# Last projection (w_out1): one half-depth column block moved into its own gemm ahead of the paired product, with the lead and the list of single tiles resized

A Trainium2 kernel in Tile, reviewed for correctness before it was run.

## The reference

~~~python
import math
import jax, jax.numpy as jnp
from jax import lax
import numpy as np
D_MODEL = 2048
BATCH = 1
SEQ = 256
DEPTH = 2
HEAD_DIM = 64
A_HEADS = 16
A_KV_HEADS = 2
A_REP = A_HEADS // A_KV_HEADS
A_WINDOW = 128
B_HEADS = 16
B_PATTERNS = ((128, 1), (512, 4), (2048, 16))
BLK = 128
NUM_BUCKETS = 32
REL_MAX_DISTANCE = 2048
N_ATTN_HEADS = A_HEADS + B_HEADS
A_WIDTH = A_HEADS * HEAD_DIM
A_KV_WIDTH = A_KV_HEADS * HEAD_DIM
B_WIDTH = B_HEADS * HEAD_DIM
EVEN_MIX = A_WIDTH + B_WIDTH
EVEN_IN = 2 * A_WIDTH + 2 * A_KV_WIDTH + 4 * B_WIDTH
C_WIDTH = 2 * D_MODEL
C_GROUPS = 16
C_GROUP_DIM = C_WIDTH // C_GROUPS
C_CHUNK = 128
C_IN = 3 * C_WIDTH
N_EVEN = (DEPTH + 1) // 2
N_ODD = DEPTH // 2
EPS = 1e-6
NEG = -1e30
SCALE = HEAD_DIM ** -0.5
kernel_name = 'hybrid_swa_dilated_sgu_trunk'
def _rms(x, g):
    xf = x.astype(jnp.float32)
    y = xf * lax.rsqrt(jnp.mean(xf * xf, axis=-1, keepdims=True) + EPS)
    return y * g.astype(jnp.float32)
def _t5_bucket(dist):
    n = np.maximum(dist, 0)
    max_exact = NUM_BUCKETS // 2
    large = max_exact + (np.log(np.maximum(n, 1) / max_exact)
                         / np.log(REL_MAX_DISTANCE / max_exact)
                         * (NUM_BUCKETS - max_exact)).astype(np.int32)
    large = np.minimum(large, NUM_BUCKETS - 1)
    return np.where(n < max_exact, n, large).astype(np.int32)
def _block_dist():
    a = np.arange(BLK)[:, None]
    b = np.arange(2 * BLK)[None, :]
    return BLK + a - b
def _rel_bias_block(table, dil):
    bucket = _t5_bucket(_block_dist() * dil)
    return table.astype(jnp.float32)[bucket].transpose(2, 0, 1)
def _band_mask(nb, max_dist):
    dist = _block_dist()
    key_idx = np.arange(nb)[:, None, None] * BLK - BLK + np.arange(2 * BLK)[None, None, :]
    return (dist >= 0)[None] & (dist <= max_dist)[None] & (key_idx >= 0)
def _blocks(x, nb):
    L = x.shape[-2]
    x = jnp.pad(x, [(0, 0)] * (x.ndim - 2) + [(0, nb * BLK - L), (0, 0)])
    return x.reshape(x.shape[:-2] + (nb, BLK, x.shape[-1]))
def _with_prev(xb):
    prev = jnp.pad(xb, [(0, 0)] * (xb.ndim - 3) + [(1, 0), (0, 0), (0, 0)])[..., :-1, :, :]
    return jnp.concatenate([prev, xb], axis=-2)
def _band_parts(q, k, v, bias, max_dist):
    L = q.shape[-2]
    nb = -(-L // BLK)
    qb = _blocks(q, nb)
    kb = _with_prev(_blocks(k, nb))
    vb = _with_prev(_blocks(v, nb))
    s = jnp.einsum('bgrnqd,bgnkd->bgrnqk', qb, kb) + bias[:, :, None]
    s = jnp.where(_band_mask(nb, max_dist), s, NEG)
    m = jnp.max(s, axis=-1)
    p = jnp.exp(s - m[..., None])
    l = jnp.sum(p, axis=-1)
    u = jnp.einsum('bgrnqk,bgnkd->bgrnqd', p, vb)
    m = m.reshape(m.shape[:-2] + (nb * BLK,))[..., :L]
    l = l.reshape(l.shape[:-2] + (nb * BLK,))[..., :L]
    u = u.reshape(u.shape[:-3] + (nb * BLK, HEAD_DIM))[..., :L, :]
    return m, l, u
def _mixer_a(q, k, v, gq, gk, sinks, table):
    Bn, S, _ = q.shape
    q = _rms(q.reshape(Bn, S, A_HEADS, HEAD_DIM), gq) * SCALE
    k = _rms(k.reshape(Bn, S, A_KV_HEADS, HEAD_DIM), gk)
    v = v.reshape(Bn, S, A_KV_HEADS, HEAD_DIM).astype(jnp.float32)
    q = q.reshape(Bn, S, A_KV_HEADS, A_REP, HEAD_DIM).transpose(0, 2, 3, 1, 4)
    k = k.transpose(0, 2, 1, 3)
    v = v.transpose(0, 2, 1, 3)
    bias = _rel_bias_block(table, 1).reshape(A_KV_HEADS, A_REP, BLK, 2 * BLK)
    m, l, u = _band_parts(q, k, v, bias, A_WINDOW - 1)
    snk = sinks.astype(jnp.float32).reshape(1, A_KV_HEADS, A_REP, 1)
    mx = jnp.maximum(m, snk)
    w = jnp.exp(m - mx)
    o = u * (w / (l * w + jnp.exp(snk - mx)))[..., None]
    return o.transpose(0, 3, 1, 2, 4).reshape(Bn, S, A_WIDTH)
def _mixer_b(q, k, v, gq, gk, table):
    Bn, S, _ = q.shape
    q = (_rms(q.reshape(Bn, S, B_HEADS, HEAD_DIM), gq) * SCALE).transpose(0, 2, 1, 3)
    k = _rms(k.reshape(Bn, S, B_HEADS, HEAD_DIM), gk).transpose(0, 2, 1, 3)
    v = v.reshape(Bn, S, B_HEADS, HEAD_DIM).astype(jnp.float32).transpose(0, 2, 1, 3)
    ms, ls, us = [], [], []
    for window, dil in B_PATTERNS:
        L = S // dil
        def strided(t):
            return t.reshape(Bn, B_HEADS, L, dil, HEAD_DIM).transpose(0, 1, 3, 2, 4).reshape(Bn, B_HEADS * dil, L, HEAD_DIM)
        bias = jnp.repeat(_rel_bias_block(table, dil), dil, axis=0)[:, None]
        m, l, u = _band_parts(strided(q)[:, :, None], strided(k), strided(v), bias, window // dil)
        ms.append(m.reshape(Bn, B_HEADS, dil, L).transpose(0, 1, 3, 2).reshape(Bn, B_HEADS, S))
        ls.append(l.reshape(Bn, B_HEADS, dil, L).transpose(0, 1, 3, 2).reshape(Bn, B_HEADS, S))
        us.append(u.reshape(Bn, B_HEADS, dil, L, HEAD_DIM).transpose(0, 1, 3, 2, 4).reshape(Bn, B_HEADS, S, HEAD_DIM))
    m_all = jnp.stack(ms)
    mx = jnp.max(m_all, axis=0)
    w = jnp.exp(m_all - mx)
    num = jnp.sum(w[..., None] * jnp.stack(us), axis=0)
    den = jnp.sum(w * jnp.stack(ls), axis=0)
    o = num / den[..., None]
    return o.transpose(0, 2, 1, 3).reshape(Bn, S, B_WIDTH)
def _even_layer(x, ln_g, w_in, qk_g, sinks, w_out, rel_bias):
    h = _rms(x, ln_g).astype(x.dtype)
    z = h @ w_in
    cuts = np.cumsum([A_WIDTH, A_KV_WIDTH, A_KV_WIDTH, A_WIDTH, B_WIDTH, B_WIDTH, B_WIDTH]).tolist()
    qa, ka, va, ga, qb, kb, vb, gb = jnp.split(z, cuts, axis=-1)
    ya = _mixer_a(qa, ka, va, qk_g[0], qk_g[1], sinks, rel_bias[:, :A_HEADS])
    yb = _mixer_b(qb, kb, vb, qk_g[2], qk_g[3], rel_bias[:, A_HEADS:])
    y = jnp.concatenate([ya * jax.nn.silu(ga.astype(jnp.float32)),
                         yb * jax.nn.silu(gb.astype(jnp.float32))], axis=-1)
    return x + y.astype(x.dtype) @ w_out
def _odd_layer(x, ln_g, w_in, v_g, w_s, b_s, w_out):
    Bn, S, _ = x.shape
    h = _rms(x, ln_g).astype(x.dtype)
    z = h @ w_in
    uv = jax.nn.gelu(z[..., :2 * C_WIDTH].astype(jnp.float32), approximate=False)
    gate = jax.nn.silu(z[..., 2 * C_WIDTH:].astype(jnp.float32))
    u, v = uv[..., :C_WIDTH], uv[..., C_WIDTH:]
    v = _rms(v, v_g).reshape(Bn, S // C_CHUNK, C_CHUNK, C_GROUPS, C_GROUP_DIM)
    ws = w_s.astype(jnp.float32) * np.tril(np.ones((C_CHUNK, C_CHUNK), np.float32))
    s = jnp.einsum('gts,bnsgc->bntgc', ws, v) + b_s.astype(jnp.float32).T[:, :, None]
    y = u * s.reshape(Bn, S, C_WIDTH) * gate
    return x + y.astype(x.dtype) @ w_out
def setup_inputs(seed: int = 0) -> dict:
    key = jax.random.key(seed)
    ks = jax.random.split(key, 14)
    f32 = jnp.float32
    nrm = lambda k, shape, sc: jax.random.normal(k, shape, f32) * sc
    return {
        'x': nrm(ks[0], (BATCH, SEQ, D_MODEL), 1.0),
        'ev_ln_g': 1.0 + nrm(ks[1], (N_EVEN, D_MODEL), 0.01),
        'ev_w_in': nrm(ks[2], (N_EVEN, D_MODEL, EVEN_IN), D_MODEL ** -0.5),
        'ev_qk_g': 1.0 + nrm(ks[3], (N_EVEN, 4, HEAD_DIM), 0.01),
        'ev_sinks': nrm(ks[4], (N_EVEN, A_HEADS), 1.0),
        'ev_w_out': nrm(ks[5], (N_EVEN, EVEN_MIX, D_MODEL), EVEN_MIX ** -0.5),
        'od_ln_g': 1.0 + nrm(ks[6], (N_ODD, D_MODEL), 0.01),
        'od_w_in': nrm(ks[7], (N_ODD, D_MODEL, C_IN), D_MODEL ** -0.5),
        'od_v_g': 1.0 + nrm(ks[8], (N_ODD, C_WIDTH), 0.01),
        'od_w_s': nrm(ks[9], (N_ODD, C_GROUPS, C_CHUNK, C_CHUNK), C_CHUNK ** -0.5),
        'od_b_s': 1.0 + nrm(ks[10], (N_ODD, C_GROUPS, C_CHUNK), 0.01),
        'od_w_out': nrm(ks[11], (N_ODD, C_WIDTH, D_MODEL), C_WIDTH ** -0.5),
        'rel_bias': nrm(ks[12], (NUM_BUCKETS, N_ATTN_HEADS), 0.2),
    }
def reference(x, ev_ln_g, ev_w_in, ev_qk_g, ev_sinks, ev_w_out, od_ln_g, od_w_in,
              od_v_g, od_w_s, od_b_s, od_w_out, rel_bias):
    for i in range(DEPTH):
        j = i // 2
        if i % 2 == 0:
            x = _even_layer(x, ev_ln_g[j], ev_w_in[j], ev_qk_g[j], ev_sinks[j], ev_w_out[j], rel_bias)
        else:
            x = _odd_layer(x, od_ln_g[j], od_w_in[j], od_v_g[j], od_w_s[j], od_b_s[j], od_w_out[j])
    return x
_first_inputs = setup_inputs
def setup_inputs(seed=0):
    import zlib
    import numpy as np
    out = dict(_first_inputs(seed))
    spreads = {}
    factors = {'ev_ln_g': 8.0,
     'ev_qk_g': 8.0,
     'ev_sinks': 7.087,
     'od_ln_g': 8.0,
     'od_v_g': 8.0,
     'od_b_s': 8.0}
    for name, (base, spread) in spreads.items():
        noise = np.random.default_rng([zlib.crc32(name.encode()), seed]).standard_normal(out[name].shape)
        drawn = base * np.exp(spread * noise) if base else spread * noise
        out[name] = __import__('jax').numpy.asarray(drawn.astype(out[name].dtype))
    for name, factor in factors.items():
        out[name] = (out[name] * factor).astype(out[name].dtype)
    return out
_drawn_inputs = setup_inputs
def setup_inputs(seed=0):
    import zlib
    import numpy as np
    out = dict(_drawn_inputs(seed))
    spreads = {}
    factors = {'ev_sinks': 4.726, 'od_ln_g': 3.608, 'od_v_g': 8.0, 'od_b_s': 7.08}
    for name, (base, spread) in spreads.items():
        noise = np.random.default_rng([zlib.crc32(name.encode()), seed]).standard_normal(out[name].shape)
        drawn = base * np.exp(spread * noise) if base else spread * noise
        out[name] = __import__('jax').numpy.asarray(drawn.astype(out[name].dtype))
    for name, factor in factors.items():
        out[name] = (out[name] * factor).astype(out[name].dtype)
    return out
~~~

## The kernel before

This version deadlocked:

~~~text
DeadlockException: Deadlock detected!
Tile t1615_8033 (needed by I-8034, InstMatmult from kernel.py::463) is waiting for a slot of tag 'b6' of pool 'ps' (bufs=1); all of that tag's slots are held by x1606_7993.
Tile wraw1711_8471 (needed by I-8472, InstDMACopy from kernel.py::70) is waiting for a slot of tag 'wraw' of pool 'wpool' (bufs=6); all of that tag's slots are held by wraw1666_8264, wraw1675_8299, wraw1681_8329, wraw1687_8359, wraw1692_8387, wraw1697_8416.
If the tiles on a line above must be live at the same time, raise bufs= for their tag or give some of them another tag.
  line 817, in kernel: with tile.TileContext(nc) as tc:
~~~

~~~python
from contextlib import ExitStack
import numpy as np
import concourse.bass as bass
import concourse.tile as tile
from concourse import mybir
from concourse._compat import with_exitstack
from concourse.masks import make_identity
F32 = mybir.dt.float32
F32R = mybir.dt.float32r
I32 = mybir.dt.int32
AF = mybir.ActivationFunctionType
ALU = mybir.AluOpType
AX = mybir.AxisListType
P = 128
S = 256
D = 2048
KT = D // P
DH = 64
EVEN_IN = 6400
CW = 4096
EPS = 1e-6
NEG = -1e30
SCALE = DH ** -0.5
NBUCKET = 32
MAXD = 2048
L1, L2, WAIT0, WQ, X0, XW = 3, 5, 20, 2, 4, 8
@with_exitstack
def trunk(ctx, tc, x, xT, ev_g, w_in0, w_kva, qk_g, sinks, w_out0, od_g, w_in1, v_g, w_sT, b_s,
          w_out1, bias, badd, tri, out):
    nc = tc.nc
    cons = ctx.enter_context(tc.tile_pool(name="cons", bufs=1))
    wpool = ctx.enter_context(tc.tile_pool(name="wpool", bufs=4))
    big = ctx.enter_context(tc.tile_pool(name="big", bufs=31))
    mid = ctx.enter_context(tc.tile_pool(name="mid", bufs=9))
    dram = ctx.enter_context(tc.tile_pool(name="dram", bufs=1, space=bass.MemoryType.DRAM))
    tiny = ctx.enter_context(tc.tile_pool(name="tiny", bufs=4))
    ps = ctx.enter_context(tc.tile_pool(name="ps", bufs=1, space=bass.MemoryType.PSUM))
    def c4(shape, name, dt=F32):
        return big.tile(shape, dt, tag="c4", name=name)
    def m2(shape, name):
        return mid.tile(shape, F32, tag="m2", name=name)
    uid = [0]
    def nm(s):
        uid[0] += 1
        return f"{s}{uid[0]}"
    banks = {"g": [0, 1, 2, 3], "s": [4, 5], "t": [6], "u": [7], "x": [5, 6], "m": [7],
             "p1": [0], "p5": [1], "p7": [2], "p6": [3], "p3": [4], "p2": [0], "p4": [3], "z": [1, 2, 4, 7]}
    turn = {}
    def psum(tag, bufs=1):
        n = turn[tag] = turn.get(tag, -1) + 1
        b = banks[tag][n % len(banks[tag])]
        return ps.tile([P, 512], F32, tag=f"b{b}", name=nm(tag))
    def rsqrt(xin, n, scale):
        a = tiny.tile([P, n], F32, tag=f"ra{n}", name=nm("ra"))
        nc.vector.tensor_scalar(a, xin, scale, EPS, op0=ALU.mult, op1=ALU.add)
        y = tiny.tile([P, n], F32, tag=f"ry{n}", name=nm("ry"))
        nc.vector.tensor_scalar(y.bitcast(I32), a.bitcast(I32), -0.5, float(0x5F3759DF),
                                op0=ALU.mult, op1=ALU.add)
        t = tiny.tile([P, n], F32, tag=f"rt{n}", name=nm("rt"))
        for _ in range(3):
            nc.vector.tensor_tensor(t, y, y, op=ALU.mult)
            nc.vector.scalar_tensor_tensor(t, t, -0.5, a, op0=ALU.mult, op1=ALU.mult)
            nc.vector.scalar_tensor_tensor(y, t, 1.5, y, op0=ALU.add, op1=ALU.mult)
        return y
    def wtile(w, kt, cw, fine=False):
        raw = wpool.tile([P, 2, 512], F32, tag="wraw", bufs=6, name=nm("wraw"))
        src = w[kt // 2].rearrange("p (k n) -> p k n", k=2)
        step = 1 if fine else 2
        for j in range(0, 2, step):
            nc.sync.dma_start(raw[:, j:j + step, :cw], src[:, j:j + step, :])
        hi = wpool.tile([P, 2, 512], F32R, tag="whi", name=nm("whi"))
        lo = wpool.tile([P, 2, 512], F32R, tag="wlo", name=nm("wlo"))
        for j in range(0, 2, step):
            js = slice(j, j + step)
            nc.scalar.copy(hi[:, js, :cw], raw[:, js, :cw])
            nc.vector.tensor_tensor(lo[:, js, :cw], raw[:, js, :cw], hi[:, js, :cw].bitcast(F32),
                                    op=ALU.subtract)
        return hi, lo
    def split(raw):
        hi = wpool.tile([P, 2, 512], F32R, tag="whi", name=nm("whi"))
        lo = wpool.tile([P, 2, 512], F32R, tag="wlo", name=nm("wlo"))
        nc.scalar.copy(hi, raw)
        nc.vector.tensor_tensor(lo, raw, hi.bitcast(F32), op=ALU.subtract)
        return hi, lo
    fillers = []
    def fill():
        while fillers:
            try:
                next(fillers[0])
                return
            except StopIteration:
                fillers.pop(0)
    def gemm(aT, nkt, w, cw, pre=None, last=None):
        tag = "z" if last else "g"
        acc = [(psum(tag), 0, 0, cw), (psum(tag), 1, 0, cw)]
        ends = {0: nkt - 1, 1: nkt - 3 if last else nkt - 1}
        for k0 in range(0, nkt, 2):
            if pre is not None:
                pre(k0)
            fine = pre is not None and k0 == 0
            whi, wlo = wtile(w, k0, cw, fine)
            if last and k0 == nkt - 2:
                last(acc.pop()[0])
                h = cw // 2
                acc += [(psum(tag), 1, 0, h), (psum(tag), 1, h, cw)]
            work = [(g, k) for g in acc for k in range(2)]
            if fine:
                work.sort(key=lambda t: t[1])
            for n, ((bank, tt, a, b), k) in enumerate(work):
                kt = k0 + k
                ah, al = aT(kt)
                sl = slice(tt * P, (tt + 1) * P)
                st, en = kt == 0, kt in (nkt - 1, ends[tt])
                if b - a < cw:
                    st = k == 0
                o = bank[:, :b - a]
                nc.tensor.matmul(o, ah[:, sl], whi[:, k, a:b], start=st, stop=False)
                nc.tensor.matmul(o, ah[:, sl], wlo[:, k, a:b], start=False, stop=False)
                nc.tensor.matmul(o, al[:, sl], whi[:, k, a:b], start=False, stop=en)
                if n % 2:
                    fill()
        return acc if last else [g[0] for g in acc]
    def quarter(aT, tt, odd):
        def get(j):
            h, l = aT(2 * j + odd)
            return h[:, tt * P:(tt + 1) * P], l[:, tt * P:(tt + 1) * P]
        return get
    def form(sT, f):
        def get(j):
            h, l = sT(j // 2)
            return h[:, f, j % 2, :], l[:, f, j % 2, :]
        return get
    def quarter_tile(w, c, k, b, name, pool=True):
        t = (c4([P, 2, 512], nm(name)) if pool else
             wpool.tile([P, 2, 512], F32, tag="wraw", bufs=6, name=nm(name)))
        eng = nc.gpsimd if pool else nc.sync
        eng.dma_start(t, w[c][b:b + 2, :, k * 512:(k + 1) * 512].rearrange("j p n -> p j n"))
        return t
    def product(bank, a, parts, s, start, stop):
        hi, lo = parts
        for r in range(2):
            ah, al = a(2 * s + r)
            nc.tensor.matmul(bank, ah, hi[:, r, :], start=start and r == 0, stop=False)
            nc.tensor.matmul(bank, ah, lo[:, r, :], start=False, stop=False)
            nc.tensor.matmul(bank, al, hi[:, r, :], start=False, stop=stop and r == 1)
        fill()
    def tiles(aT, singles):
        for w, c, kt0, nkt, take in singles:
            acc = [psum("x"), psum("x")]
            for k0 in range(kt0, kt0 + nkt, 2):
                whi, wlo = wtile(w[c], k0, 512)
                for tt in range(2):
                    for k in range(2):
                        ah, al = aT(k0 + k)
                        sl = slice(tt * P, (tt + 1) * P)
                        st, en = k0 + k == kt0, k0 + k == kt0 + nkt - 1
                        nc.tensor.matmul(acc[tt], ah[:, sl], whi[:, k, :], start=st, stop=False)
                        nc.tensor.matmul(acc[tt], ah[:, sl], wlo[:, k, :], start=False, stop=False)
                        nc.tensor.matmul(acc[tt], al[:, sl], whi[:, k, :], start=False, stop=en)
                    fill()
                last = k0 + 2 == kt0 + nkt
                if last:
                    take(c, acc)
                yield last
    def pair_first(aT, sT, w, c0, c1, blk, box):
        a = {"p1": quarter(aT, 0, 0), "p5": form(sT, 0), "p3": form(sT, 3), "p6": form(sT, 1),
             "p7": form(sT, 2)}
        bank = {}
        add = lambda o, i: nc.vector.tensor_tensor(o, o, i, op=ALU.add)
        def load(s):
            b = blk + 2 * s
            return (quarter_tile(w, c0, 0, b, "b11"), quarter_tile(w, c1, 0, b, "b12"),
                    quarter_tile(w, c1, 1, b, "b22"))
        nxt = load(0)
        yield
        for s in range(4):
            b11, b12, b22 = nxt
            box["t2"].append(b11)
            for p in ("p1", "p5", "p3", "p6", "p7"):
                if s == 0:
                    bank[p] = psum(p)
                if p == "p5":
                    add(b11, b12)
                elif p == "p6":
                    add(b11, b22)
                elif p == "p7":
                    add(b12, b22)
                raw = b22 if p == "p3" else b12 if p == "p7" else b11
                product(bank[p], a[p], split(raw), s, s == 0, s == 3)
                if s < 3 and p == "p3":
                    nxt = load(s + 1)
                if s == 3 and p == "p6":
                    p1, u2 = (m2([P, 512], nm(k)) for k in ("p1", "u2"))
                    nc.scalar.copy(p1, bank["p1"])
                    nc.vector.tensor_tensor(u2, p1, bank["p6"], op=ALU.subtract)
                    xs = m2([P, 512], nm("xs"))
                    nc.vector.tensor_tensor(xs, u2, bank["p5"], op=ALU.add)
                if s == 3 and p == "p7":
                    u3 = m2([P, 512], nm("u3"))
                    nc.vector.tensor_tensor(u3, u2, bank["p7"], op=ALU.add)
                    box["take_neg"](c1, (xs, xs), (bank["p3"], bank["p7"]))
                    box["sums"] = (p1, u3)
                yield
    def pair_rest(aT, w, c0, blk, box):
        a2, a4 = quarter(aT, 0, 1), quarter(aT, 1, 1)
        p2, p4 = psum("p2"), psum("p4")
        for s in range(4):
            t2 = box["t2"][s]
            b21 = quarter_tile(w, c0, 1, blk + 2 * s, "b21", False)
            product(p2, a2, split(b21), s, s == 0, s == 3)
            yield
            nc.vector.tensor_tensor(t2, t2, b21, op=ALU.add)
            product(p4, a4, split(t2), s, s == 0, s == 3)
            if s == 3:
                box["take2"](c0, box["sums"], (p2, p4))
            yield
    def mix(products, n, singles, m):
        done, hold = 0, 0
        for i in range(n):
            next(products)
            hold -= 1
            while done < (i + 1) * (m - 2) // n and hold <= 0:
                done += 1
                if next(singles):
                    hold = 2
        while done < m:
            done += 1
            next(singles)
    def pair_beside(aT, sT, w, c0, c1, kt0, singles, lead, n1, n2, take_neg, take2):
        box = {"t2": [], "take_neg": take_neg, "take2": take2}
        ch = tiles(aT, singles)
        at = lambda kt: aT(kt0 + kt)
        first = pair_first(at, sT, w, c0, c1, kt0 // 2, box)
        for i in range(lead):
            if i == 2:
                next(first)
            next(ch)
        mix(first, 20, ch, n1)
        mix(pair_rest(at, w, c0, kt0 // 2, box), 8, ch, n2)
        assert next(ch, None) is None
    wz = cons.tile([P, P], F32, name="wz")
    nc.vector.memset(wz, 0.0)
    wa = cons.tile([P, 1], F32, name="wa")
    nc.scalar.activation(wa, wz[:, 0:1], AF.Copy)
    warm = psum("t", 1)
    for _ in range(11):
        nc.tensor.matmul(warm[:, 0:P], wz, wz, start=True, stop=True)
    g0 = cons.tile([P, KT], F32, name="g0")
    nc.scalar.dma_start(g0, ev_g)
    ident = cons.tile([P, P], F32, name="ident")
    make_identity(nc, ident)
    hT = [None] * 4
    xTt = [None] * 4
    def load_hT(kt):
        q, r = divmod(kt, 4)
        if r == 0:
            hT[q] = (c4([P, 4, S], nm("hTh"), F32R), c4([P, 4, S], nm("hTl"), F32R))
            xTt[q] = c4([P, 4, S], nm("xT"))
        raw = xTt[q]
        nc.sync.dma_start(raw[:, r:r + 2, :],
                          xT[kt // 2].rearrange("p (k t) -> p k t", k=2))
        hi, lo = hT[q]
        for j in range(r, r + 2):
            gk = g0[:, 4 * q + j:4 * q + j + 1]
            nc.scalar.activation(hi[:, j, :], raw[:, j, :], AF.Copy, scale=gk)
            nc.vector.scalar_tensor_tensor(lo[:, j, :], raw[:, j, :], gk, hi[:, j, :].bitcast(F32),
                                           op0=ALU.mult, op1=ALU.subtract)
    def hTk(kt):
        hi, lo = hT[kt // 4]
        return hi[:, kt % 4, :], lo[:, kt % 4, :]
    ss0 = cons.tile([P, 2, 4], F32, name="ss0")
    def row_squares(tt, j):
        xp = xps.pop(0)
        nc.scalar.activation(xp, xp, AF.Square, accum_out=ss0[:, tt, j:j + 1])
    xps = []
    def load_x(tt):
        for j in range(4):
            xps.append(m2([P, 512], nm("xp")))
            nc.sync.dma_start(xps[-1], x[tt * P:(tt + 1) * P, j * 512:(j + 1) * 512])
    def row_rstd(ss, n, name):
        s2 = cons.tile([P, 2], F32, name=name + "s")
        nc.vector.tensor_reduce(s2, ss, axis=AX.X, op=ALU.add)
        r = rsqrt(s2, 2, 1.0 / n)
        keep = cons.tile([P, 2], F32, name=name)
        nc.vector.tensor_copy(keep, r)
        return keep
    def evac(acc, cw, func=AF.Copy, name="z", rs=None):
        z = c4([P, 2, 512], nm(name))
        for tt in range(2):
            nc.scalar.activation(z[:, tt, :cw], acc[tt][:, :cw], func, scale=rs[:, tt:tt + 1])
        return z
    def headnorm(z, nh):
        sq = c4([P, 2, 512], nm("sq"))
        w = nh * DH
        nc.gpsimd.tensor_tensor(sq[:, :, :w], z[:, :, :w], z[:, :, :w], op=ALU.mult)
        s = tiny.tile([P, 2 * nh], F32, tag=f"hs{nh}", name=nm("hs"))
        nc.vector.tensor_reduce(s.rearrange("p (t h) -> p t h", t=2),
                                sq[:, :, :w].rearrange("p t (h d) -> p t h d", d=DH),
                                axis=AX.X, op=ALU.add)
        r = rsqrt(s, 2 * nh, 1.0 / DH)
        return r
    def scaled(z, r, nh):
        w = nh * DH
        nc.gpsimd.tensor_tensor(
            z[:, :, :w].rearrange("p t (h d) -> p t h d", d=DH),
            z[:, :, :w].rearrange("p t (h d) -> p t h d", d=DH),
            r.rearrange("p (t h) -> p t h", t=2).unsqueeze(3).broadcast_to([P, 2, nh, DH]),
            op=ALU.mult)
    def pair_T(z, p0, n):
        tp = psum("t", 1)
        for j in range(n):
            for tt in range(2):
                nc.tensor.transpose(tp[:, j * 256 + tt * P:j * 256 + (tt + 1) * P],
                                    z[:, tt, (p0 + j) * P:(p0 + j + 1) * P], ident)
        return tp[:, :n * 256].rearrange("p (a t) -> p a t", a=n)
    def q_T(z, scale, box):
        q0 = c4([P, 4, P], nm("q0"))
        q1 = c4([P, 2, 4, P], nm("q1"), F32R)
        box.extend((q0, q1))
        for p0 in range(0, 4, 2):
            tp = pair_T(z, p0, 2)
            ps_ = slice(p0, p0 + 2)
            nc.scalar.activation(q1[:, 0, ps_, :], tp[:, :, P:2 * P], AF.Copy, scale=scale)
            nc.vector.scalar_tensor_tensor(q1[:, 1, ps_, :], tp[:, :, P:2 * P], scale,
                                           q1[:, 0, ps_, :].bitcast(F32),
                                           op0=ALU.mult, op1=ALU.subtract)
            nc.scalar.activation(q0[:, ps_, :], tp[:, :, 0:P], AF.Copy, scale=scale)
            yield
            yield
    def k_T(z, npair, box):
        k0 = c4([P, npair, P], nm("k0"))
        kh = c4([P, npair, S], nm("kh"), F32R)
        kl = c4([P, npair, S], nm("kl"), F32R)
        box.extend((k0, kh, kl))
        for p0 in range(0, npair, 2):
            tp = pair_T(z, p0, 2)
            ps_ = slice(p0, p0 + 2)
            nc.scalar.copy(kh[:, ps_, :], tp)
            nc.vector.tensor_tensor(kl[:, ps_, :], tp, kh[:, ps_, :].bitcast(F32), op=ALU.subtract)
            nc.scalar.copy(k0[:, ps_, :], tp[:, :, 0:P])
            yield
            yield
    def qk_norm(z):
        scaled(z, headnorm(z, 8), 8)
        return z
    def ka_norm(z):
        r = headnorm(z, 2)
        dup = c4([P, 2, 256], nm("kdup"))
        for j in range(2):
            nc.gpsimd.tensor_tensor(
                dup[:, :, j * 128:(j + 1) * 128].rearrange("p t (c d) -> p t c d", c=2),
                z[:, :, j * DH:(j + 1) * DH].unsqueeze(2).broadcast_to([P, 2, 2, DH]),
                r.rearrange("p (t h) -> p t h", t=2)[:, :, j:j + 1].unsqueeze(3)
                .broadcast_to([P, 2, 2, DH]),
                op=ALU.mult)
        return dup
    def bias_tile(mix, h):
        bt = c4([P, 4, 256], nm("bias"))
        nc.scalar.copy(bt, ba[:, mix:mix + 1, :].broadcast_to([P, 4, 256]))
        nc.gpsimd.dma_start(bt, bias[(mix * 16 + h) // 4].rearrange("p (h k) -> p h k", h=4),
                            accum_op=ALU.add)
        return bt
    def attention(mix, h0, first_bias, qTb, kTb, vfn, ydst):
        (q0, q1), (k0, kh, kl) = qTb, kTb
        bts = [first_bias, None]
        st = {}
        grp = {}
        def scores(i0):
            if i0 % 4 == 0:
                nmx = tiny.tile([P, 4, 2], F32, tag="nmx", name=nm("nmx"))
                mx = tiny.tile([P, 4, 2], F32, tag="mx", name=nm("mx"))
                l = tiny.tile([P, 4, 2], F32, tag="l", name=nm("l"))
                grp[i0 // 4] = (bts[i0 // 4], mx, nmx, l)
            bt, mx, nmx, l = grp[i0 // 4]
            pq = i0 // 2
            kp = (h0 + i0) // 8 if mix == 0 else pq
            sps = [psum("s", 2), psum("s", 2)]
            halves = [slice(0, 64), slice(64, 128)]
            for qpart, kpart, st_, en_ in ((0, kh, True, False), (0, kl, False, False),
                                           (1, kh, False, True)):
                for sp, half in zip(sps, halves):
                    nc.tensor.matmul(sp[:, 0:256], q1[half, qpart, pq, :], kpart[half, kp, :],
                                     start=st_, stop=en_)
            for sp, half in zip(sps, halves):
                nc.tensor.matmul(sp[:, 256:384], q0[half, pq, :], k0[half, kp, :],
                                 start=True, stop=True)
            for i, sp in zip((i0, i0 + 1), sps):
                h = h0 + i
                j = i % 4
                sb = m2([P, 384], nm("sb"))
                nc.vector.tensor_tensor_reduce(out=sb[:, 0:256], in0=sp[:, 0:256],
                                               in1=bt[:, j, :],
                                               scale=1.0, scalar=NEG, op0=ALU.add, op1=ALU.max,
                                               accum_out=mx[:, j, 1:2])
                nc.vector.tensor_tensor_reduce(out=sb[:, 256:384], in0=sp[:, 256:384],
                                               in1=bt[:, j, P:2 * P],
                                               scale=1.0, scalar=NEG, op0=ALU.add, op1=ALU.max,
                                               accum_out=mx[:, j, 0:1])
                if mix == 0:
                    nc.vector.tensor_scalar(nmx[:, j, :], mx[:, j, :], snk[:, h:h + 1], -1.0,
                                            op0=ALU.max, op1=ALU.mult)
                else:
                    nc.vector.tensor_scalar(nmx[:, j, :], mx[:, j, :], -1.0, None, op0=ALU.mult)
                pr = m2([P, 384], nm("pr"))
                nc.scalar.activation(pr[:, 0:256], sb[:, 0:256], AF.Exp, bias=nmx[:, j, 1:2],
                                     accum_out=l[:, j, 1:2])
                nc.scalar.activation(pr[:, 256:384], sb[:, 256:384], AF.Exp,
                                     bias=nmx[:, j, 0:1], accum_out=l[:, j, 0:1])
                st[i] = pr
        def ptrans(i):
            pr = st[i]
            tp = psum("t", 1)
            for b in range(3):
                nc.tensor.transpose(tp[:, b * P:(b + 1) * P], pr[:, b * P:(b + 1) * P], ident)
            pt = m2([P, 384], nm("pt"))
            nc.scalar.copy(pt, tp[:, 0:384])
            st[i] = pt
        ub = {}
        def pv(i):
            pt = st.pop(i)
            if i % 4 == 0:
                ub[0] = psum("u", 1)
            up = ub[0].rearrange("p (t h d) -> p t h d", t=2, d=DH)
            j = i % 4
            v0, v1 = vfn(i)
            nc.tensor.matmul(up[:, 0, j, :], pt[:, 256:384], v0, start=True, stop=True)
            nc.tensor.matmul(up[:, 1, j, :], pt[:, 0:128], v0, start=True, stop=False)
            nc.tensor.matmul(up[:, 1, j, :], pt[:, 128:256], v1, start=False, stop=True)
            if j == 3:
                _, mx, nmx, l = grp[i // 4]
                if mix == 0:
                    es = tiny.tile([P, 4, 2], F32, tag="es", name=nm("es"))
                    hh = h0 + i - 3
                    nc.vector.tensor_tensor(es, nmx,
                                            snk[:, hh:hh + 4].unsqueeze(2).broadcast_to([P, 4, 2]),
                                            op=ALU.add)
                    nc.scalar.activation(es, es, AF.Exp)
                    nc.vector.tensor_tensor(l, l, es, op=ALU.add)
                r = tiny.tile([P, 4, 2], F32, tag="rl", name=nm("rl"))
                nc.vector.reciprocal(r, l)
                yv = ydst.rearrange("p t (h d) -> p t h d", d=DH)[:, :, i - 3:i + 1, :]
                nc.vector.tensor_tensor(yv, up,
                                        r.rearrange("p h t -> p t h").unsqueeze(3)
                                        .broadcast_to([P, 2, 4, DH]), op=ALU.mult)
        for i in range(0, 8 + L2 + 1, 2):
            if i < 8:
                scores(i)
                if i == 0:
                    bts[1] = bias_tile(mix, h0 + 4)
            yield
            for k in (i, i + 1):
                if L1 <= k < 8 + L1:
                    ptrans(k - L1)
                if L2 <= k < 8 + L2:
                    pv(k - L2)
            yield
    def split_T(y, yT, q, tags):
        hi, lo = c4([P, 4, S], nm("yTh"), F32R), c4([P, 4, S], nm("yTl"), F32R)
        for p0 in range(0, 4, 2):
            tp = psum(*tags[(p0 // 2) % len(tags)])
            for j in range(2):
                for tt in range(2):
                    nc.tensor.transpose(tp[:, j * 256 + tt * P:j * 256 + (tt + 1) * P],
                                        y[:, tt, (p0 + j) * P:(p0 + j + 1) * P], ident)
            hs = hi[:, p0:p0 + 2, :].rearrange("p a t -> p (a t)")
            ls = lo[:, p0:p0 + 2, :].rearrange("p a t -> p (a t)")
            nc.scalar.copy(hs, tp)
            nc.vector.tensor_tensor(ls, tp, hs.bitcast(F32), op=ALU.subtract)
            if p0:
                yT[q] = (hi, lo)
            yield
            if len(tags) == 1:
                yield
    QA, GA, QB, KB, VB, GB = 0, 2, 4, 6, 8, 10
    yT0 = [None] * 4
    def gate_y(q, y, gate):
        nc.gpsimd.tensor_tensor(y, y, gate, op=ALU.mult)
        for _ in range(3):
            yield
        yield from split_T(y, yT0, q, [("t", 1)])
    in0 = lambda c, pre=None: gemm(hTk, KT, w_in0[c], 512, pre)
    acc = in0(QA, load_hT)
    box = []
    def first_evac():
        for _ in range(X0):
            yield
        for tt in range(2):
            load_x(tt)
            for _ in range(XW):
                yield
            for j in range(4):
                row_squares(tt, j)
                yield
        rs = row_rstd(ss0, D, "rstd0")
        box.append(rs)
        box.append(evac(acc, 512, rs=rs, name="qa"))
    fillers.append(first_evac())
    accq = in0(QA + 1)
    while len(box) < 2:
        fill()
    rs, zq = box
    zq1 = evac(accq, 512, rs=rs, name="qa")
    qk_norm(zq)
    acc1 = gemm(hTk, KT, w_kva, 256)
    qkg = cons.tile([P, 4], F32, name="qkg")
    nc.scalar.dma_start(qkg, qk_g)
    snk = cons.tile([P, 16], F32, name="snk")
    nc.scalar.dma_start(snk, sinks)
    ba = cons.tile([P, 2, 256], F32, name="ba")
    nc.scalar.dma_start(ba, badd.rearrange("m p k -> p m k"))
    gain = cons.tile([P, 2], F32, name="gain")
    for m in range(2):
        nc.vector.scalar_tensor_tensor(gain[:, m:m + 1], qkg[:, 2 * m:2 * m + 1], SCALE,
                                       qkg[:, 2 * m + 1:2 * m + 2], op0=ALU.mult, op1=ALU.mult)
    zkv = evac(acc1, 256, rs=rs, name="kva")
    dup = ka_norm(zkv)
    qk_norm(zq1)
    kTa = []
    ya = [None, None]
    yb = [None, None]
    def va(g):
        return lambda i: (zkv[:, 0, 128 + g * DH:128 + (g + 1) * DH],
                          zkv[:, 1, 128 + g * DH:128 + (g + 1) * DH])
    def attn_a(g, z):
        bt = bias_tile(0, 8 * g)
        if g == 0:
            for _ in range(WAIT0):
                yield
            yield from k_T(dup, 2, kTa)
        qTb = []
        yield from q_T(z, gain[:, 0:1], qTb)
        ya[g] = c4([P, 2, 512], nm("ya"))
        for _ in range(WQ):
            yield
        yield from attention(0, 8 * g, bt, qTb, kTa, va(g), ya[g])
    def attn_b(g, zq, zk, zv):
        bt = bias_tile(1, 8 * g)
        qTb, kTb = [], []
        yield from k_T(zk, 4, kTb)
        yield from q_T(zq, gain[:, 1:2], qTb)
        yb[g] = c4([P, 2, 512], nm("yb"))
        def vf(i):
            return zv[:, 0, i * DH:(i + 1) * DH], zv[:, 1, i * DH:(i + 1) * DH]
        for _ in range(WQ):
            yield
        yield from attention(1, 8 * g, bt, qTb, kTb, vf, yb[g])
    def gates(mix, g):
        base = GB if mix else GA
        gt = evac(in0(base + g), 512, AF.Silu, rs=rs, name="gt")
        def later():
            yield from gate_y(2 * mix + g, (yb if mix else ya)[g], gt)
        fillers.append(later())
    fillers.append(attn_a(0, zq))
    fillers.append(attn_a(1, zq1))
    gates(0, 0)
    gates(0, 1)
    for g in range(2):
        z = []
        for base in (KB, QB, VB):
            z.append(evac(in0(base + g), 512, rs=rs, name="zb"))
            if base != VB:
                qk_norm(z[-1])
        fillers.append(attn_b(g, z[1], z[0], z[2]))
    gates(1, 0)
    gates(1, 1)
    g1 = cons.tile([P, KT], F32, name="g1")
    nc.scalar.dma_start(g1, od_g)
    hT1 = [None] * 4
    ss1 = cons.tile([P, 2, 4], F32, name="ss1")
    def yTk(yT):
        def get(kt):
            while yT[kt // 4] is None:
                fill()
            return yT[kt // 4][0][:, kt % 4, :], yT[kt // 4][1][:, kt % 4, :]
        return get
    xq = [None] * 4
    xd = [[dram.tile([P, 512], F32, name=f"xd{q}{tt}") for tt in range(2)] for q in range(4)]
    def load_res(q):
        xq[q] = c4([P, 2, 512], nm("xq"))
        nc.gpsimd.dma_start(xq[q], x[:, q * 512:(q + 1) * 512].rearrange("(t p) n -> p t n", t=2))
    def resid(q, acc):
        for tt in range(2):
            xs = xq[q][:, tt, :]
            nc.vector.tensor_tensor(xs, acc[tt], xs, op=ALU.add)
            junk = m2([P, 512], nm("junk"))
            nc.scalar.activation(junk, xs, AF.Square, accum_out=ss1[:, tt, q:q + 1])
            nc.gpsimd.dma_start(xd[q][tt], xs)
    def res(q, tt):
        r = m2([P, 512], nm("res"))
        nc.gpsimd.dma_start(r, xd[q][tt])
        return r
    sT1 = [None] * 4
    def next_hT(q):
        hf = c4([P, 4, S], nm("hf"))
        for p0 in range(0, 4, 2):
            tp = psum("m")
            for j in range(2):
                for tt in range(2):
                    c = (p0 + j) * P
                    nc.tensor.transpose(tp[:, j * 256 + tt * P:j * 256 + (tt + 1) * P],
                                        xq[q][:, tt, c:c + P], ident)
            for j in range(2):
                kt = 4 * q + p0 + j
                nc.scalar.activation(hf[:, p0 + j, :], tp[:, j * 256:(j + 1) * 256], AF.Copy,
                                     scale=g1[:, kt:kt + 1])
            yield
        hi, lo = c4([P, 4, S], nm("hTh"), F32R), c4([P, 4, S], nm("hTl"), F32R)
        nc.scalar.copy(hi, hf)
        nc.vector.tensor_tensor(lo, hf, hi.bitcast(F32), op=ALU.subtract)
        hT1[q] = (hi, lo)
        yield
        sT1[q] = sums(hf)
    def sums(hf):
        e = hf.rearrange("p (j k) (t n) -> p j k t n", k=2, t=2)
        a11, a12, a21, a22 = (e[:, :, k, t, :] for t in range(2) for k in range(2))
        sf = c4([P, 4, 2, P], nm("sf"))
        tt = nc.vector.tensor_tensor
        tt(sf[:, 0], a22, a21, op=ALU.subtract)
        tt(sf[:, 1], sf[:, 0], a11, op=ALU.add)
        tt(sf[:, 2], a11, a21, op=ALU.subtract)
        tt(sf[:, 3], sf[:, 1], a12, op=ALU.subtract)
        sh, sl = c4([P, 4, 2, P], nm("sh"), F32R), c4([P, 4, 2, P], nm("sl"), F32R)
        nc.scalar.copy(sh, sf)
        nc.vector.tensor_tensor(sl, sf, sh.bitcast(F32), op=ALU.subtract)
        return sh, sl
    def sTk(sT):
        def get(q):
            while sT[q] is None:
                fill()
            return sT[q]
        return get
    load_res(0)
    for q in range(4):
        if q < 3:
            load_res(q + 1)
        acc = gemm(yTk(yT0), KT, w_out0[q], 512)
        resid(q, acc)
        fillers.append(next_hT(q))
    rs1 = row_rstd(ss1, D, "rstd1")
    trit = cons.tile([P, P], F32, name="trit")
    nc.scalar.dma_start(trit, tri)
    bst = cons.tile([P, 16], F32, name="bst")
    nc.scalar.dma_start(bst, b_s)
    nrs1 = cons.tile([P, 2], F32, name="nrs1")
    nc.vector.tensor_scalar(nrs1, rs1, -1.0, None, op0=ALU.mult)
    in1 = lambda c: gemm(yTk(hT1), KT, w_in1[c], 512)
    ssv = cons.tile([P, 2, 8], F32, name="ssv")
    vt = [None] * 8
    def have_v(c, v):
        c -= 8
        for tt in range(2):
            junk = m2([P, 512], nm("junk"))
            nc.scalar.activation(junk, v[:, tt, :], AF.Square, accum_out=ssv[:, tt, c:c + 1])
        gv = m2([P, 512], nm("gv"))
        nc.gpsimd.dma_start(gv, v_g[:, c * 512:(c + 1) * 512])
        nc.gpsimd.tensor_tensor(v, v, gv.unsqueeze(1).broadcast_to([P, 2, 512]), op=ALU.mult)
        vt[c] = v
    def take(c, acc):
        have_v(c, evac(acc, 512, AF.Gelu, rs=rs1, name="v"))
    def take_sums(c, ap, bank, scale):
        v = c4([P, 2, 512], nm("v"))
        for tt in range(2):
            nc.vector.tensor_tensor(v[:, tt, :], ap[tt], bank[tt], op=ALU.add)
            nc.scalar.activation(v[:, tt, :], v[:, tt, :], AF.Gelu, scale=scale[:, tt:tt + 1])
        have_v(c, v)
    take_neg = lambda *t: take_sums(*t, nrs1)
    take2 = lambda *t: take_sums(*t, rs1)
    pair_beside(yTk(hT1), sTk(sT1), w_in1, 8, 9, 0,
                [(w_in1, c, 0, KT, take) for c in (10, 11, 12, 13, 14)], 10, 20, 10, take_neg, take2)
    take(15, in1(15))
    ws = []
    for j in range(2):
        t = c4([P, 8, P], nm("ws"))
        nc.gpsimd.dma_start(t, w_sT[j].rearrange("s (g t) -> s g t", g=8))
        nc.gpsimd.tensor_tensor(t, t, trit.unsqueeze(1).broadcast_to([P, 8, P]), op=ALU.mult)
        wsh, wsl = c4([P, 8, P], nm("wsh"), F32R), c4([P, 8, P], nm("wsl"), F32R)
        nc.scalar.copy(wsh, t)
        nc.vector.tensor_tensor(wsl, t, wsh.bitcast(F32), op=ALU.subtract)
        ws.append((wsh, wsl))
    rsv = row_rstd(ssv, CW, "rstdv")
    yT1 = [None] * 8
    def sgu(c, u, gate):
        y = c4([P, 2, 512], nm("y"))
        vh, vl = c4([P, 2, 512], nm("vh"), F32R), c4([P, 2, 512], nm("vl"), F32R)
        for n in range(2):
            nc.scalar.activation(vh[:, n, :], vt[c][:, n, :], AF.Copy, scale=rsv[:, n:n + 1])
            nc.vector.scalar_tensor_tensor(vl[:, n, :], vt[c][:, n, :], rsv[:, n:n + 1],
                                           vh[:, n, :].bitcast(F32),
                                           op0=ALU.mult, op1=ALU.subtract)
        wsh, wsl = ws[c // 4]
        yield
        for gi in range(2):
            sp = psum("s", 2)
            o = sp.rearrange("p (n c) -> p n c", n=2)
            cs = slice(gi * 256, (gi + 1) * 256)
            g = (2 * c + gi) % 8
            nc.tensor.matmul(o, wsh[:, g, :], vh[:, :, cs], start=True, stop=False)
            nc.tensor.matmul(o, wsh[:, g, :], vl[:, :, cs], start=False, stop=False)
            nc.tensor.matmul(o, wsl[:, g, :], vh[:, :, cs], start=False, stop=True)
            nc.vector.scalar_tensor_tensor(y[:, :, cs], o, bst[:, 2 * c + gi:2 * c + gi + 1],
                                           u[:, :, cs], op0=ALU.add, op1=ALU.mult)
            yield
        while gate[0] is None:
            yield
        yield
        nc.gpsimd.tensor_tensor(y, y, gate[0], op=ALU.mult)
        yield
        yield
        yield from split_T(y, yT1, c, [("t", 1), ("u", 1)])
    for c in range(8):
        u = evac(in1(c), 512, AF.Gelu, rs=rs1, name="u")
        box = [None]
        fillers.append(sgu(c, u, box))
        acc = in1(16 + c)
        box[0] = evac(acc, 512, AF.Silu, rs=rs1, name="gt")
    def store(q, tt, a, b, o):
        nc.sync.dma_start(out[tt * P:(tt + 1) * P, q * 512 + a:q * 512 + b], o[:, :b - a])
    def put(q, acc):
        for tt in range(2):
            o = res(q, tt)
            nc.vector.tensor_tensor(o, acc[tt], o, op=ALU.add)
            store(q, tt, 0, 512, o)
    sT2 = [None] * 4
    xe = [[dram.tile([P, 512], F32, name=f"xe{q}{tt}") for tt in range(2)] for q in range(4)]
    def half_sums(q):
        while yT1[4 + q] is None:
            yield
        hi, lo = yT1[4 + q]
        yf = c4([P, 4, S], nm("yf"))
        nc.vector.tensor_tensor(yf, hi.bitcast(F32), lo.bitcast(F32), op=ALU.add)
        yield
        sT2[q] = sums(yf)
        yield
    def put_half(q, acc):
        for tt in range(2):
            o = res(q, tt)
            nc.vector.tensor_tensor(o, acc[tt], o, op=ALU.add)
            nc.gpsimd.dma_start(xe[q][tt], o)
    def half_res(q, tt):
        r = m2([P, 512], nm("half"))
        nc.gpsimd.dma_start(r, xe[q][tt])
        return r
    def put_sums(q, ap, bank, op):
        for tt in range(2):
            r = half_res(q, tt)
            o = m2([P, 512], nm("o"))
            nc.vector.tensor_tensor(o, ap[tt], bank[tt], op=ALU.add)
            nc.vector.tensor_tensor(o, r, o, op=op)
            store(q, tt, 0, 512, o)
    def whole(q, get, nkt, w, rs_):
        def most(bank):
            nc.vector.tensor_tensor(rs_[1], bank, rs_[1], op=ALU.add)
        for bank, tt, a, b in gemm(get, nkt, w, 512, last=most):
            o = m2([P, 512], nm("o"))
            nc.vector.tensor_tensor(o[:, :b - a], bank[:, :b - a], rs_[tt][:, a:b], op=ALU.add)
            store(q, tt, a, b, o)
    for q in range(4):
        fillers.append(half_sums(q))
    pair_beside(yTk(yT1), sTk(sT2), w_out1, 0, 1, KT,
                [(w_out1, 2, 0, 32, put)] + [(w_out1, q, 0, KT, put_half) for q in (1, 0, 3)],
                10, 20, 10, lambda *t: put_sums(*t, ALU.subtract), lambda *t: put_sums(*t, ALU.add))
    whole(3, lambda kt: yTk(yT1)(KT + kt), KT, w_out1[3][KT // 2:],
          [half_res(3, tt) for tt in range(2)])
def _bucket(dist):
    n = np.maximum(dist, 0)
    half = NBUCKET // 2
    large = half + (np.log(np.maximum(n, 1) / half) / np.log(MAXD / half) * (NBUCKET - half)).astype(np.int32)
    return np.where(n < half, n, np.minimum(large, NBUCKET - 1)).astype(np.int32)
def _tiles(w, cw):
    k, n = w.shape
    t = w.reshape(k // 256, 2, P, n // cw, cw).transpose(3, 0, 2, 1, 4)
    return np.ascontiguousarray(t).reshape(n // cw, k // 256, P, 2 * cw)
def _layout(x, ev_ln_g, ev_w_in, ev_qk_g, ev_sinks, ev_w_out, od_ln_g, od_w_in, od_v_g, od_w_s,
            od_b_s, od_w_out, rel_bias):
    c = np.ascontiguousarray
    x2 = np.asarray(x)[0]
    d = P + np.arange(P)[:, None] - np.arange(2 * P)[None, :]
    cnt = ((d >= 0) & (d <= 128)).astype(np.int64) + ((d >= 0) & (d % 4 == 0)) + ((d >= 0) & (d % 16 == 0))
    badd = np.full((2, P, 2 * P), NEG, np.float32)
    badd[0][(d >= 0) & (d <= 127)] = 0.0
    badd[1][cnt > 0] = np.log(cnt[cnt > 0]).astype(np.float32)
    s = np.arange(P)
    tri = (s[:, None] <= s[None, :]).astype(np.float32)
    qk = np.asarray(ev_qk_g)[0]
    w0 = np.asarray(ev_w_in)[0]
    bias = np.asarray(rel_bias).T[:, _bucket(d)]
    w_sT = np.asarray(od_w_s)[0].transpose(2, 0, 1)
    return {
        "x": c(x2),
        "xT": _tiles(x2.T, S)[0],
        "ev_g": c(np.asarray(ev_ln_g)[0].reshape(KT, P).T),
        "w_in0": _tiles(np.concatenate([w0[:, :1024], w0[:, 1280:]], axis=1), 512),
        "w_kva": _tiles(w0[:, 1024:1280], 256)[0],
        "qk_g": c(np.concatenate([qk, qk], axis=1).T),
        "sinks": c(np.broadcast_to(np.asarray(ev_sinks)[0][None], (P, 16))),
        "w_out0": _tiles(np.asarray(ev_w_out)[0], 512),
        "od_g": c(np.asarray(od_ln_g)[0].reshape(KT, P).T),
        "w_in1": _tiles(np.asarray(od_w_in)[0], 512),
        "v_g": c(np.broadcast_to(np.asarray(od_v_g)[0][None], (P, CW))),
        "w_sT": c(w_sT.reshape(P, 2, 1024).transpose(1, 0, 2)),
        "b_s": c(np.asarray(od_b_s)[0].T),
        "w_out1": _tiles(np.asarray(od_w_out)[0], 512),
        "bias": c(bias.reshape(8, 4, P, 256).transpose(0, 2, 1, 3)).reshape(8, P, 1024),
        "badd": badd,
        "tri": tri,
    }
def kernel(**inputs):
    import concourse.bacc as bacc
    from concourse.bass_utils import run_bass_kernel_spmd
    nc = bacc.Bacc("TRN2", target_bir_lowering=False, num_devices=1)
    arrays, args = {}, []
    for name, a in _layout(**inputs).items():
        arrays[f"in_{name}_dram"] = a
        args.append(nc.dram_tensor(f"in_{name}_dram", a.shape, mybir.dt.from_np(a.dtype),
                                   kind="ExternalInput").ap())
    args.append(nc.dram_tensor("out_0_dram", (S, D), F32, kind="ExternalOutput").ap())
    with tile.TileContext(nc) as tc:
        trunk(tc, *args)
    r = run_bass_kernel_spmd(nc, [arrays], core_ids=[0])
    return r.results[0]["out_0_dram"].reshape(1, S, D)
~~~

## The change

The previous build deadlocked because a full-depth accumulator of `tiles` held bank b6 while the last `sgu` filler still needed b6 for its transposes. The change runs the first-half product of column block 3 as an ordinary `gemm` on the "g" banks before `pair_beside`, so the remaining fillers finish while that gemm issues. Block 3 then leaves the list of singles, and the lead shrinks from 10 to 2 so that the step counts still add up. The prefetch of the pair's first weights moves to the last lead step when the lead is short.

~~~diff
--- before.py
+++ after.py
@@ -231,9 +231,9 @@
         ch = tiles(aT, singles)
         at = lambda kt: aT(kt0 + kt)
         first = pair_first(at, sT, w, c0, c1, kt0 // 2, box)
         for i in range(lead):
-            if i == 2:
+            if i == min(2, lead - 1):
                 next(first)
             next(ch)
         mix(first, 20, ch, n1)
         mix(pair_rest(at, w, c0, kt0 // 2, box), 8, ch, n2)
@@ -755,11 +755,12 @@
             nc.vector.tensor_tensor(o[:, :b - a], bank[:, :b - a], rs_[tt][:, a:b], op=ALU.add)
             store(q, tt, a, b, o)
     for q in range(4):
         fillers.append(half_sums(q))
+    put_half(3, gemm(yTk(yT1), KT, w_out1[3], 512))
     pair_beside(yTk(yT1), sTk(sT2), w_out1, 0, 1, KT,
-                [(w_out1, 2, 0, 32, put)] + [(w_out1, q, 0, KT, put_half) for q in (1, 0, 3)],
-                10, 20, 10, lambda *t: put_sums(*t, ALU.subtract), lambda *t: put_sums(*t, ALU.add))
+                [(w_out1, 2, 0, 32, put)] + [(w_out1, q, 0, KT, put_half) for q in (1, 0)],
+                2, 20, 10, lambda *t: put_sums(*t, ALU.subtract), lambda *t: put_sums(*t, ALU.add))
     whole(3, lambda kt: yTk(yT1)(KT + kt), KT, w_out1[3][KT // 2:],
           [half_res(3, tt) for tt in range(2)])
 def _bucket(dist):
     n = np.maximum(dist, 0)
~~~

## The check

The check is the build for the chip, then a run in the instruction-level simulator with its race detector on. The run must end, and the outputs must be finite and agree with the reference within bounds. The ways it can end:

A. it passes
B. a data race: two accesses to the same memory (SBUF, PSUM or DRAM) that nothing orders, a PSUM bank conflict among them
C. a semaphore race: a wait that different increments can meet, or an increment or clear that is not ordered with a wait and can change what the wait sees
D. deadlock or hang: instructions wait on each other for ever, whether the build finds the cycle, the simulator stops, or the run times out
E. NaN or inf turns up in an output or on the way
F. wrong values: finite, but they differ from the reference by more than the check allows
G. a read of memory that was never written or still holds another tile's data, or an access out of bounds
H. the build refuses the kernel: no space, an operand or instruction that the hardware rules do not allow, or a check of the builder such as low-precision accumulation
I. the chip stops the program with an error

## The review, before the run

**The old deadlock (b6).** After `in1(23)`, `sgu(7)` stands in its `while gate[0] is None` loop with five yields left. The new `gemm(yTk(yT1), KT, w_out1[3], 512)` runs 8 k-pairs with 2 `fill()` calls each, so 16 fills. Five of them finish `sgu(7)`, including its `("t", 1)` and `("u", 1)` transposes. The next eight run the four `half_sums`. Every b6 and b7 tile of the fillers is therefore written before `psum("x")` first takes b5 and b6, and the old cycle is gone.

**Other banks.** The gemm's "g" accumulators are evacuated by `put_half(3, ...)` before p1, p5, p7 and p6 take b0 to b3. p2 follows p1 on b0 and p4 follows p6 on b3, both after their readers. "z" takes b1, b2, b4 and b7 last. No cycle found.

**Slots.** For c4, yT1 holds 16 and sT2 holds 8. At most six quarter tiles are live while all of them are, giving 30 of 31. The m2, wraw, whi and wlo tiles are short-lived. Safe.

**Generator counts.** The singles now take 16 + 8 + 8 = 32 steps, and lead + n1 + n2 = 2 + 20 + 10 = 32, so the final assert holds. `pair_first` yields 21 times: once in the lead at `i == 1`, then 20 in `mix`. The first `pair_beside` keeps `min(2, 9) == 2` and is unchanged.

**DRAM scratch `xe`: the least trusted place.** `put_half(q, acc)` writes `xe[q][tt]`, and `put_sums` reads it through `half_res(q, tt)`. Tile orders a read after a write only if the code emits the write first, so the step numbers matter.
- `put(2)` is emitted at single step 16, `put_half(1)` at step 24 and `put_half(0)` at step 32.
- `box["take_neg"](c1, ...)` calls `put_sums(1, ...)` at s = 3, "p7". That is the twentieth product of the first `mix`, i = 19.
- Before that product at most 19·18//20 = 17 singles of the mix have run, plus 2 of the lead: step 19. `hold` can only lower this number.
- The whole first mix ends at step 22, still short of 24. So `nc.gpsimd.dma_start(r, xe[1][tt])` is emitted before anything has written `xe[1]`.
- `box["take2"](c0, ...)` calls `put_sums(0, ...)` at i = 7 of the second mix. By then 22 + 7 = 29 steps have run, and `put_half(0)` comes at step 32. `xe[0]` is also read before its write.

With the old lead of 10 the same points stood at step 27 (≥ 24) and 30 + 7 = 37 (≥ 32), so both reads followed their writes. Cutting the lead by 8 removed that margin. Block 3 was the last single, so taking it out did not move blocks 1 and 0 any earlier in the list.

Nothing else writes `xe[1]` or `xe[0]`, and no guard in `half_res` waits for the tile. The later `put_half` becomes a write after the read, which cannot repair it. `xe[3]` is safe: its write is emitted before the pair, and `whole` reads it at the end.

**How it would show.** The read is of a DRAM tile with no prior write. The builder or simulator may refuse it directly. Otherwise the NaN fill flows through `r` into columns 512–1023 and 0–511 of `out`. The early read could also appear as a read that never becomes ready.

**Numerics and shapes.** `gemm` without `last` returns two [128, 512] banks, which `put_half` expects. `w_out1[3]` indexed by `kt // 2` covers blocks 0–7, matching yT1[0..3]; `whole` then uses `w_out1[3][KT // 2:]`. Safe.

Chances: A 3%, B 2%, C 1%, D 9%, E 17%, F 4%, G 56%, H 7%, I 1%.

Forecast: G

## The result

The version produced NaN or inf.

~~~text
NonfiniteError: xe10_7986 has 65536 nan elements, 100%
~~~

## The repair

A later version passed the same check. Against the failing version:

~~~diff
--- before.py
+++ after.py
@@ -232,7 +232,7 @@
         at = lambda kt: aT(kt0 + kt)
         first = pair_first(at, sT, w, c0, c1, kt0 // 2, box)
         for i in range(lead):
-            if i == min(2, lead - 1):
+            if i == 1:
                 next(first)
             next(ch)
         mix(first, 20, ch, n1)
@@ -758,7 +758,7 @@
         fillers.append(half_sums(q))
     put_half(3, gemm(yTk(yT1), KT, w_out1[3], 512))
     pair_beside(yTk(yT1), sTk(sT2), w_out1, 0, 1, KT,
-                [(w_out1, 2, 0, 32, put)] + [(w_out1, q, 0, KT, put_half) for q in (1, 0)],
+                [(w_out1, q, 0, KT, put_half) for q in (1, 0)] + [(w_out1, 2, 0, 32, put)],
                 2, 20, 10, lambda *t: put_sums(*t, ALU.subtract), lambda *t: put_sums(*t, ALU.add))
     whole(3, lambda kt: yTk(yT1)(KT + kt), KT, w_out1[3][KT // 2:],
           [half_res(3, tt) for tt in range(2)])
~~~

## Which parts matter

Each of these was run through the same check:

- only the part of the repair at lines 235 to 235 (from `if i == min(2, lead - 1):`) of the failing version: produced NaN or inf, as before
- only the part of the repair at lines 761 to 761 (from `[(w_out1, 2, 0, 32, put)] + [(w_out1, q, 0, KT, put_half) for q in (1,`) of the failing version: passed the check

## Why

**The fault.** The last `pair_beside` call passes its singles as `[(w_out1, 2, 0, 32, put)] + [(w_out1, q, 0, KT, put_half) for q in (1, 0)]` with a lead of 2. The DRAM tiles `xe[1]` and `xe[0]` are written by `put_half` and read by `half_res` inside `put_sums`. The lead and the list order together place both reads ahead of their writes in code order. Nothing in `half_res` waits, and at the time of the read there is no earlier write for Tile to order it after.

**The arithmetic.** Each step of `tiles` covers two k-tiles, and the last step of a single calls `take`. Block 2 takes steps 1–16, block 1 takes 17–24 and block 0 takes 25–32. So `put_half(1, ...)` is emitted at step 24 and `put_half(0, ...)` at step 32.

- `pair_first` is primed once in the lead, so the product numbered i = 19 in the first `mix` is s = 3, "p7". That product calls `box["take_neg"](c1, ...)`, which is `put_sums(1, ...)`.
- `mix` calls `next(products)` before the singles of the same trip. Before i = 19 it has run 19·18//20 = 17 singles, and the lead ran 2. The read comes after step 19 and the write at step 24.
- `take2` runs at i = 7 of the second mix, after 2 + 20 + 7 = 29 steps. The write of `xe[0]` comes at step 32.

**The message.** The tiles are named `f"xe{q}{tt}"`, so `xe10` is `xe[1][0]`, the first tile that `put_sums(1, ...)` reads. Its size is 128 × 512 = 65536, and the tool reports that many NaN elements, 100%. That is a whole scratch tile still in its unwritten state, not a numerical overflow.

**Where the change lost the order.** With a lead of 10 the same two reads fell after steps 10 + 17 = 27 and 30 + 7 = 37, past the writes at 24 and 32. Cutting the lead by 8 removed that margin. Removing block 3 could not restore it, because block 3 stood last in the list. The earlier version deadlocked in the build, so its order never ran in the simulator.

**The repair.** Line 761 puts blocks 1 and 0 first and block 2 last. The `put_half` calls then fall at steps 8 and 16, ahead of the reads after steps 19 and 29. The run with only this line passed, so it is the whole cure. It is a real one: each read now follows the write it needs, so Tile can order the two. Block 2 may come last because nothing in the pair reads its result; `put` stores it straight to `out`.

Line 235 has nothing to do with the fault. In the failing call `lead` is 2, so `min(2, lead - 1)` is already 1. The new test only moves the prefetch one step earlier in the first `pair_beside`, whose lead is 10. Run alone, it again ended in NaN or inf.

**Not settled.** The message does not say which access raised it. It does not mention `xe[0]`; that second early read is shown by the count only. With `n1` kept at 20, a lead of at least 7, so that lead + 17 reaches 24, would put the read of `xe[1]` after its write. At lead 7 and `n2` 5 the write of `xe[0]` at step 32 would still come after its read. Neither was run.

## On a chip

Yes by the code, though not run: `put_sums` would add whatever bytes lay in `xe[1]` and `xe[0]` before `put_half` wrote them, so columns 0–1023 of `out` would be wrong unless those bytes happened to hold the right values. The NaN comes from how the simulator fills unwritten memory; what the DRAM would hold on a chip is not shown, and there the result could be finite and give no error.

## The review in hindsight

The review named the cause and the place, and chose another letter. The deciding step was to number the singles and place both reads on that scale: `put_sums(1, ...)` after step 19 against a write at 24, and `put_sums(0, ...)` after 29 against 32. The tool's `xe10` bears out the first, and the passing run of line 761 alone fits both.

The miss is in how the fault would show: "The builder or simulator may refuse it directly. Otherwise the NaN fill flows through `r`". A direct refusal was given 56% and NaN 17%, without asking which kind of bad read this was. The `xe` tiles are declared once each, under their own names, in a DRAM pool that is not recycled among them in this code. So the read was of bytes never written rather than of another tile's data. The review knew of the NaN fill, and for such bytes of these F32 DRAM tiles that fill is what reports the fault. The two letters overlap in meaning here, so the symptom had to decide.

The aside about "a read that never becomes ready" did not come true either: the build finished and the run reached a non-finite check.

## What to carry to other kernels

When generators interleave two streams and one stream reads scratch that the other writes, number the steps and check that every write is emitted before its read. Repeat the count whenever a lead, a list order or a list length changes. Tile can order a read only after a write that already stands earlier in the code. A counter assert such as `assert next(ch, None) is None` proves that all steps of the singles ran, not that they ran in a usable order.
